# A change to a kernel

A Trainium2 kernel in raw Bass. Each change is traced through the code before it is run; then its result is given, and at the end why.

## The inputs

From the reference program:

~~~python
D_MODEL = 1024
BATCH = 1
SEQ = 512
DEPTH = 1
FOX_HEADS = 8
FOX_HEAD_DIM = 64
FOX_WIDTH = FOX_HEADS * FOX_HEAD_DIM
DIFF_HEADS = 4
DIFF_QK_DIM = 64
DIFF_V_DIM = 2 * DIFF_QK_DIM
DIFF_WIDTH = DIFF_HEADS * DIFF_V_DIM
BRANCH_WIDTH = 512
N_BRANCHES = 2
BLOCK_Q = 128
ROPE_THETA = 10000.0
NORM_EPS = 1e-6
SUBLN_EPS = 1e-5
SPLIT_SIZES = [
    FOX_WIDTH,
    FOX_WIDTH,
    FOX_WIDTH,
    FOX_HEADS,
    FOX_WIDTH,
    DIFF_HEADS * 2 * DIFF_QK_DIM,
    DIFF_HEADS * 2 * DIFF_QK_DIM,
    DIFF_WIDTH,
    DIFF_WIDTH,
    N_BRANCHES * D_MODEL,
]
N_IN = sum(SPLIT_SIZES)
SPLIT_POINTS = [int(v) for v in np.cumsum(SPLIT_SIZES)[:-1]]
MEM_LEN = 256
A_HEADS = 8
A_HEAD_DIM = 64
A_WIDTH = A_HEADS * A_HEAD_DIM
MOBA_BLOCK = 256
MOBA_TOPK = 3
Q_BLOCK = 128
G_HEADS = 4
G_WIDTH = D_MODEL - A_WIDTH
G_HEAD_V = G_WIDTH // G_HEADS
G_KEY_WIDTH = G_WIDTH // 2
G_HEAD_K = G_KEY_WIDTH // G_HEADS
G_GATE_RANK = 16
G_GATE_NORM = 16.0
G_CHUNK = 64
X_HEADS = 4
def setup_inputs(seed=0):
    out = dict(first_inputs(seed))
    for name, value in second_inputs(seed + 1).items():
        if name != "x":
            out[name + "_2"] = value
    return out
def setup_inputs(seed=0):
    import zlib
    import numpy as np
    out = dict(_drawn_inputs(seed))
    spreads = {}
    factors = {'b_gate_2': 3.925,
     'g_norm_2': 4.151,
     'norm_xattn_2': 8.0,
     'norm_mem_2': 8.0,
     'norm_mlp_2': 6.568}
    for name, (base, spread) in spreads.items():
        noise = np.random.default_rng([zlib.crc32(name.encode()), seed]).standard_normal(out[name].shape)
        drawn = base * np.exp(spread * noise) if base else spread * noise
        out[name] = __import__('jax').numpy.asarray(drawn.astype(out[name].dtype))
    for name, factor in factors.items():
        out[name] = (out[name] * factor).astype(out[name].dtype)
    return out
~~~

## The kernel

This version passes the check below. Parts that the changes do not touch are left out, as marked.

~~~python
from contextlib import ExitStack
import math
import numpy as np
import concourse.bass as bass
from concourse import mybir
F32 = mybir.dt.float32
F32R = mybir.dt.float32r
BF16 = mybir.dt.bfloat16
I32 = mybir.dt.int32
ALU = mybir.AluOpType
ACT = mybir.ActivationFunctionType
AX = mybir.AxisListType.X
# ... lines 13 to 124 left out
FILLING = {"fox": [("qa", 2, 0, 4, 2), ("ka", 2, 8, 4, 2), ("za", 0, 16, 5, 4)],
# ... lines 126 to 143 left out
    at = filling_at(attention, m)
# ... lines 145 to 168 left out
def make_plan():
# ... lines 170 to 174 left out
    p.attention("fox_pv", "AD", 32, 1, "fox")
# ... lines 176 to 212 left out
S0 = {"fox": 0, "diff": 32, "moba": 64, "x": 96}
R0 = {"norm1": 0, "fox": 8, "diff": 40, "mix": 56, "moba": 64, "mem": 96, "nx": 100, "x": 108, "nmlp": 124}
H0 = {"norm1": 0, "mix": 4, "mem": 8, "nx": 10, "nmlp": 14}
Q0 = {"norm1": 0, "mix": 4, "mem": 8, "nx": 10, "nmlp": 14, "final": 18}
V0 = {"fox": 0, "diff": 32, "moba": 48, "x": 80}
# ... lines 218 to 239 left out
def two_blocks_kernel(nc, a, out):
# ... lines 241 to 254 left out
    with ExitStack() as ctx:
# ... lines 256 to 268 left out
        def sem(name):
            return ctx.enter_context(nc.semaphore(name))
# ... lines 271 to 273 left out
        B = {}
# ... lines 275 to 279 left out
        B |= region(
            [("q_st", act8, F32R), ("k_hh", act8, F32R), ("k_l", act8, F32R),
# ... lines 282 to 304 left out
            [("pad_t", [P, 2 * T], F32), ("t_lo", [P, 4, T], F32R)],
            [("g_a", [P, 4, PT_COLS], F32), ("g_kd", [P, 2, T], F32), ("pad_k", [P, P_COLS - 2 * T], F32),
             ("g_kx", [P, 2, 3, P], F32)],
            [("s_sq", [P, 4, PT_COLS], F32R)],
            [("pad_q", [P, 4 * PT_COLS + P_COLS], F32), ("q_one", [P, 2, T], F32R)],
            [("pad_b", [P, 4 * PT_COLS + P_COLS], F32), ("bias_a", [P, 9 * 256], F32R)],
            [("h_m2", [P, 2, D], F32), ("gain2", [P, 2, D], F32), ("junk2", [P, D], BF16),
             ("mem_lo", [P, KT, MEM], F32R), ("xpt_hi", [P, 2 * T], F32R), ("xpt_lo", [P, 2 * T], F32R),
             ("xp", [P, NT, MEM], F32)],
            [("pad_n", [P, 4608], F32), ("h_m3", [P, 2, D], F32)],
            [("wd_a", [P, 2, HALF], F32), ("u2", [P, 2, T], F32), ("u3", [P, 2, T], F32),
             ("wd_b", [P, 6, HALF], F32)])
        B |= region(
            [("y_0", [P, NT, T], F32), ("y_1", [P, NT, T], F32)],
            [("gain", [P, 2, D], F32), ("junk", [P, D], BF16), ("junk_y", [P, T], BF16), ("lam_v", [P, 4, HD], F32)],
            [("x_res", [P, NT, D], F32)])
        ident = sb("ident", [P, P], F32)
        flip = sb("flip", [P, P], F32R)
        ones = sb("ones", [P, P], F32)
        ones_r = sb("ones_r", [P, P], F32R)
        bias_c = sb("bias_c", [P, 256], F32R)
        ident_b = sb("ident_b", [P, P], BF16)
        future_b = sb("future_b", [P, P], BF16)
        c_row = sb("c_row", [P, T], F32R)
        b_forget = sb("b_forget", [P, 1], F32)
        g_subln = sb("g_subln", [P, 1], F32)
        b_gate = sb("b_gate", [P, 2], F32)
        g_gain = sb("g_gain", [P, 1], F32)
        rp_table = sb("rp_table", [P, 8], F32)
        lam_d = sb("lam_d", [P, 2], F32)
        lam_e = sb("lam_e", [P, 2], F32)
        neg_lam = sb("neg_lam", [P, 1], F32)
        minus_half = sb("minus_half", [P, 1], F32)
        eps_n = sb("eps_n", [P, 2], F32)
        act_one = sb("act_one", [P, 1], F32)
        sumsq = sb("sumsq", [P, 26, 2], F32)
        var = sb("var", [P, 26], F32)
        rstd = sb("rstd", [P, 26], F32)
        neg_max = sb("neg_max", [P, 112], F32)
        denom = sb("denom", [P, 112], F32)
        rden = sb("rden", [P, 112], F32)
        g_tail = sb("g_tail", [P, 2, NT], F32)
        lin = ctx.enter_context(nc.psum_tensor("lin", [P, 4, T], F32))
        sc = ctx.enter_context(nc.psum_tensor("sc", [P, 2, T], F32))
        tr = ctx.enter_context(nc.psum_tensor("tr", [P, 2, T], F32))
        w_loaded = [sem(f"w_loaded{i}") for i in range(2)]
        w_slot_free = sem("w_slot_free")
        w_hi_s = sem("w_hi_s")
        w_lo_s = sem("w_lo_s")
        ones_made = sem("ones_made")
        gain_rows = sem("gain_rows")
        gain_spread = sem("gain_spread")
        lin_step = sem("lin_step")
        act_evac = sem("act_evac")
        dve_evac = sem("dve_evac")
        consts_made = sem("consts_made")
        small_in = sem("small_in")
        x_in_s = [sem(f"x_in{t}") for t in range(NT)]
        sq_done = sem("sq_done")
        var_done = sem("var_done")
        rstd_done = sem("rstd_done")
        h_ready = sem("h_ready")
        tr_done = sem("tr_done")
        tr_hi = sem("tr_hi")
        tr_lo = sem("tr_lo")
        s_done = sem("s_done")
        s_max = sem("s_max")
        s_exp = sem("s_exp")
        s_rec = sem("s_rec")
        s_norm = sem("s_norm")
        pd_done = sem("pd_done")
        y_norm = sem("y_norm")
        dve_self = sem("dve_self")
        act_self = sem("act_self")
        pool_self = sem("pool_self")
        small_in2 = sem("small_in2")
        gain_in = [sem(f"gain_in{i}") for i in range(6)]
        lam_exp = sem("lam_exp")
        lam_ready = sem("lam_ready")
        lam_times = sem("lam_times")
# ... lines 385 to 390 stand in the diff
        k_empty = sem("k_empty")
        k_twice = sem("k_twice")
        za_silu = sem("za_silu")
        zb_silu = sem("zb_silu")
        ya_gated = sem("ya_gated")
        yb_gated = sem("yb_gated")
        rope_in = sem("rope_in")
        rot_mul = sem("rot_mul")
        rope_done = sem("rope_done")
        rope_hi = sem("rope_hi")
        rope_lo = sem("rope_lo")
        sq_t = sem("sq_t")
        sq_lo = sem("sq_lo")
        sum_t = sem("sum_t")
        sums_read = sem("sums_read")
        root_done = sem("root_done")
        cross_done = sem("cross_done")
        cross_read = sem("cross_read")
        level_done = sem("level_done")
        level_read = sem("level_read")
        pv_done = sem("pv_done")
        pv_read = sem("pv_read")
        y_hi_s = sem("y_hi_s")
        y_lo_s = sem("y_lo_s")
        mg_sum = sem("mg_sum")
        mg_hi = sem("mg_hi")
        mg_lo = sem("mg_lo")
        x_again = [sem(f"x_again{t}") for t in range(NT)]
        post_var = sem("post_var")
        post_root = sem("post_root")
        x1_ready = sem("x1_ready")
        x1_parked = sem("x1_parked")
        x1_back = [sem(f"x1_back{t}") for t in range(NT)]
        gla_in = sem("gla_in")
        gla_const = sem("gla_const")
        beta_ready = sem("beta_ready")
        beta_out = sem("beta_out")
        bias_in = sem("bias_in")
        gla_ln = sem("gla_ln")
        gd_done = sem("gd_done")
        ge_done = sem("ge_done")
        gz_done = sem("gz_done")
        mem_in_s = sem("mem_in_s")
        u_hi_s = sem("u_hi_s")
        u_lo_s = sem("u_lo_s")
        wd_loaded = [sem(f"wd_loaded{i}") for i in range(8)]
        t1_made = sem("t1_made")
        t2_made = [sem(f"t2_made{i}") for i in range(2)]
        t3_made = [sem(f"t3_made{i}") for i in range(2)]
        t4_made = [sem(f"t4_made{i}") for i in range(2)]
        u_square = sem("u_square")
        s_made = sem("s_made")
        m1_copied = sem("m1_copied")
        down_read = sem("down_read")
        gain_copied = sem("gain_copied")
        partial_added = sem("partial_added")
        final_ready = sem("final_ready")
        out_done = sem("out_done")
        def as_f32(ap):
            return ap.bitcast(F32)
        def blocks(buf, slot, i):
            base = buf[:, slot, P * i:P * i + P]
            return bass.AP(base.tensor, base.offset, [list(base.ap[0]), [PT_STRIDE, i + 1], [1, P]])
        def diagonal(buf, slot):
            return buf[:, slot, :].rearrange("p (a b) -> p a b", b=P)[:, 0:13:4, :]
        def queries(place, h):
            return B["qk2"][:, h // 2, 0, h % 2, :] if place == 2 else B["q_st"][:, h, :]
        def keys(place, h):
            return B["qk2"][:, h // 2, 1, h % 2, :] if place == 2 else B["k_hh"][:, h, :]
        def keys_rest(place, h):
            return B["qk2"][:, h // 2, 2, h % 2, :] if place == 2 else B["k_l"][:, h, :]
        def values_of(name):
            return B["v_hl2" if name == "va2" else "v_hl"]
        def place_of(name):
            return 2 if name in ("qa2", "ka2") else 0
        def x_probs(part, h):
            if h % 2 == 0:
                return B["xpt_" + part][:, :].rearrange("p (j q) -> p j q", j=2)
            return B["xq_" + part][:, 0:2, :]
        def y_split(n):
# ... lines 471 to 508 left out
        def raw_ready(engine, u, off=None):
            r = RAW[u]
            engine.wait_ge(w_loaded[r % 2], 16 * (r // 2 + 1) + (off or HERE).half * 8)
        def split_done(engine, u, off=HERE):
            engine.wait_ge(w_lo_s, u + 1 + off.half)
        def slot_free(engine, u, off=None):
# ... lines 515 to 526 left out
        def down_step(it, n, part=1):
# ... lines 528 to 542 left out
        def _(sp):
# ... lines 544 to 574 left out
            for u in range(U["out1"][0], U["mlp"][0]):
# ... lines 576 to 584 left out
                elif u == U["kx"][0]:
                    sp.wait_ge(s_done, S0["moba"] + 32)
# ... lines 587 to 621 left out
                    continue
                cols = slice(0, T) if n == 3 else slice(0, D)
                sp.wait_ge(final_ready, n + 1)
                sp.dma_start(x_out[:, t, cols], B["x_res"][:, t, cols]).then_inc(out_done, 16)
            sp.wait_ge(out_done, 16 * (NT + 1))
            sp.wait_ge(x1_parked, 16 * NT)
            sp.wait_ge(beta_out, 32)
        @block.gpsimd
        def _(pool):
            own = [0]
            def link(ins):
                own[0] += 1
                ins.then_inc(pool_self, 1)
                pool.wait_ge(pool_self, own[0])
            def root(n):
                pool.wait_ge(var_done, n + 1)
                pool.tensor_tensor(rstd[:, n:n + 1], var[:, n:n + 1], minus_half[:, :], ALU.pow)\
                    .then_inc(rstd_done, 1)
            def normalise(v, s, p):
                pool.wait_ge(s_rec, v + 1)
                pool.tensor_scalar(p, p, rden[:, s:s + 1], 1.0, ALU.mult, ALU.mult).then_inc(s_norm, 1)
            pool.memset(ones[:, :], 1.0).then_inc(ones_made, 1)
            pool.wait_ge(ones_made, 1)
            for buf, value in ((ident[:, :], 0.0), (as_f32(ones_r[:, :]), 1.0), (as_f32(flip[:, :]), 0.0), (ident_b[:, :], 0.0),
                               (future_b[:, :], 0.0), (minus_half[:, :], -0.5),
                               (eps_n[:, 0:1], SUBLN_EPS), (eps_n[:, 1:2], EPS)):
                link(pool.memset(buf, value))
            for buf, sign, base in ((ident[:, :], -1, 0), (flip[:, :], 1, 1 - P), (ident_b[:, :], -1, 0)):
                link(pool.affine_select(out=buf, in_=as_f32(buf) if buf.dtype == F32R else buf, compare_op=ALU.not_equal, fill=1.0,
                                        base=base, pattern=[[sign, P]], channel_multiplier=1))
            pool.affine_select(out=future_b[:, :], in_=future_b[:, :], compare_op=ALU.is_ge, fill=FAR, base=0,
                               pattern=[[-1, P]], channel_multiplier=1).then_inc(consts_made, 1)
            for t in range(NT):
                root(N0["norm1"] + t)
            emptied = [0]
            def empty_rows(place, heads):
                for h in heads:
                    other = 64 - 64 * (h % 2)
                    pool.memset(as_f32(keys_rest(place, h)[other:other + 64]), 0.0).then_inc(k_empty, 1)
                    emptied[0] += 1
                    pool.wait_ge(k_empty, emptied[0])
            pool.wait_ge(rstd_done, N0["norm1"] + 4)
            for n in range(2):
                pool.memset(as_f32(B["q_one"][64 - 64 * n:128 - 64 * n, n, :]), 1.0).then_inc(q_ones, 1)
                pool.wait_ge(q_ones, n + 1)
            empty_rows(0, range(8))
            def queries_with_ones(h):
                rows = slice(64 * (h % 2), 64 * (h % 2) + 64)
                pool.wait_ge(act_evac, AN[G["qa"][h // 2]])
                if h >= 2:
                    pool.wait_ge(s_done, S0["fox"] + 4 * (h - 1))
                pool.tensor_copy(B["q_one"][rows, h % 2, :], queries(0, h)[rows]).then_inc(q_copied, 1)
                pool.wait_ge(q_copied, h + 1)
            def keys_twice(n, c):
                for head in range(2):
                    own, other = 64 * head, 64 - 64 * head
                    k = keys(n, 2 * c + head)
                    pool.tensor_copy(k[other:other + 64], k[own:own + 64]).then_inc(k_twice, 1)
                    pool.wait_ge(k_twice, 8 * n + 2 * c + head + 1)
            def keys_of(name, n, c):
                pool.wait_ge(act_evac, AN[G[name][c]])
                keys_twice(n, c)
            def causal_norm(name, keys, place, behind, after_tile=lambda m: None):
                for m in range(32):
                    i, n = m % 4, P * (m % 4 + 1)
                    normalise(V0[name] + m, S0[name] + m, B["p0"][:, P_OFF[i]:P_OFF[i] + n])
                    if m in behind:
                        pool.wait_ge(s_norm, V0[name] + m + 1)
                        keys_of(keys, place, 2 + behind.index(m))
                    after_tile(m)
            for h in range(2):
                queries_with_ones(h)
            pool.wait_ge(c_ready, 1)
            for h in range(8):
                other = 64 - 64 * (h % 2)
                pool.dma_start(keys_rest(0, h)[other:other + 2], c_row[h:h + 33:32, :]).then_inc(c_spread, 16)
            for c in range(2):
                keys_of("ka", 0, c)
            def next_queries(m):
                if m % 4 == 3 and m // 4 + 2 < 8:
# ... lines 702 to 707 stand in the diff
                    pool.wait_ge(rope_in, 32)
                t_b = B["t_b"][:, c % 2, :]
                pool.tensor_tensor(t_b, t_b, B["rope_s"][:, :], ALU.mult).then_inc(rot_mul, 1)
                pool.wait_ge(rot_mul, c + 1)
                if c >= 6:
                    pool.wait_ge(rope_hi, c - 1)
                    keys_twice(1, c - 6)
            for c in range(2, 4):
                pool.wait_ge(rope_hi, c + 5)
                keys_twice(1, c)
            for w in range(16):
                i, n, s = w % 4, P * (w % 4 + 1), S0["diff"] + 2 * w
                pool.wait_ge(s_rec, V0["diff"] + w + 1)
                pool.tensor_scalar(rden[:, s + 1:s + 2], rden[:, s + 1:s + 2], neg_lam[:, :], 1.0, ALU.mult, ALU.mult)\
                    .then_inc(lam_times, 1)
                normalise(V0["diff"] + w, s, B["p0"][:, P_OFF[i]:P_OFF[i] + n])
            pool.wait_ge(y_lo_s, 8)
            pool.dma_start(B["gain"][:, 0, :], row("g_post")).then_inc(gain_in[1], 16)
            pool.dma_start(B["gain"][:, 1, :], row("norm_mix_2")).then_inc(gain_in[2], 16)
            for pair in range(2):
                for t in (2 * pair, 2 * pair + 1):
                    r = N0["post"] + t
                    pool.wait_ge(post_var, t + 1)
                    pool.tensor_tensor(rstd[:, r:r + 1], var[:, r:r + 1], minus_half[:, :], ALU.pow)\
                        .then_inc(post_root, 1)
                for t in (2 * pair, 2 * pair + 1):
                    root(N0["mix"] + t)
            pool.wait_ge(lin_step, ST[G["out1"][7]])
            link(pool.memset(B["g_keep"][:, :], 1.0))
            link(pool.memset(B["g_keep"][:, 0:T:P], 0.0))
            pool.wait_ge(x1_parked, 16 * NT)
            pool.wait_ge(tr_done, R0["mix"] + 8)
            for h in range(4):
                ins = pool.memset(diagonal(B["g_a"], h), 0.0)
            ins.then_inc(gla_const, 1)
            pool.wait_ge(gd_done, 2)
            pool.wait_ge(beta_out, 32)
            empty_rows(2, range(4))
            for c in range(2):
                keys_of("ka2", 2, c)
            pool.wait_ge(pv_done, 4)
            empty_rows(2, range(4, 8))
            causal_norm("moba", "ka2", 2, (12, 21))
            for t in range(2):
                root(N0["mem"] + t)
            for t in range(NT):
                root(N0["nx"] + t)
            for m in range(16):
                normalise(V0["x"] + m, S0["x"] + m, B["xp"][:, m % 4, :])
            for t in range(NT):
                root(N0["nmlp"] + t)
            for it in range(FF_CHUNKS):
                for part in range(2):
                    pool.wait_ge(t1_made, 2 * it + part + 1)
                    pool.wait_ge(wd_loaded[2 * B22 + part], 16 * (it + 1))
                    pool.dma_start(wd(B12, part), wd(B22, part), accum_op=ALU.add).then_inc(t3_made[part], 16)
                for part in range(2):
                    pool.wait_ge(t3_made[part], 16 * (it + 1))
                    split_done(pool, down_half(it, 0, part))
                    pool.dma_start(wd(B11, part), wd(B12, part), accum_op=ALU.add).then_inc(t2_made[part], 16)
                for part in range(2):
                    pool.wait_ge(t2_made[part], 16 * (it + 1))
                    split_done(pool, down_half(it, 2, part))
                    pool.dma_start(wd(B21, part), wd(B11, part), accum_op=ALU.add).then_inc(t4_made[part], 16)
            for n in range(NT):
                root(N0["final"] + n)
        @block.tensor
        def _(pe):
            def bank(g, cols=T):
                return lin[:, g % 4, 0:cols]
            def claim(g, off=HERE):
                k = g - 4
                if k < 0:
                    return
                if "D" in K_[k]:
                    pe.wait_ge(dve_evac, DN[k] + off.dve)
                else:
                    pe.wait_ge(act_evac, AN[k] + off.act)
            def three(o, lh, ll, rh, rl, start, stop):
                pe.matmul(o, lh, rh, start=start, stop=False)
# ... lines 788 to 941 left out
            def stacked_scores(s, place, h, i, extra=None, q_rest=None):
# ... lines 943 to 951 left out
                pe.matmul(o, q, keys_rest(place, h)[:, 0:n], start=False, stop=True).then_inc(s_done, 1)
# ... lines 953 to 1002 left out
                            x_value_quarter(at.group)
                        else:
                            t_product(phase, n0 + at.group, KT * at.part // span, KT * (at.part + 1) // span, hh, hl)
                    if values_head(m) is not None:
                        values(values_head(m))
            pe.wait_ge(ones_made, 1)
            for n in range(WARM):
                pe.matmul(lin[:, 3, 0:P], ones[:, :], ones[:, :], start=True, stop=True)
            pe.wait_ge(gain_in[0], 16)
            pe.wait_ge(gain_rows, 1)
            for j in range(2):
                mm = pe.matmul(sc[:, j, :], ones[0:97, :], B["gain"][0:97, 0, T * j:T * j + T], start=True, stop=True)
            mm.then_inc(gain_spread, 1)
            pe.wait_ge(consts_made, 1)
            hh, hl = B["h_hi"], B["h_lo"]
            for n in range(2 * WARM):
                pe.matmul(lin[:, 3, 0:P], ident_b[:, :], future_b[:, :], start=True, stop=True)
            for t in range(2):
                turn_tile("norm1", t, B["x_m"][:, t, :])
            def value_block(t, q, lo_last=True):
                u, g = U["va"][q], G["va"][0]
                wh, wl = slots(u, 2)
                o, c = bank(g + t), slice(P * t, P * t + P)
                if q == 0:
                    claim(g + t)
                    if t >= 2:
                        pe.wait_ge(tr_lo, norm1_lo((1, 0), (1, 1)))
                pe.wait_ge(w_hi_s, u + 1)
                pe.wait_ge(tr_hi, R0["norm1"] + 2 * t + q // 2 + 1)
                for k in range(2):
                    pe.matmul(o, hh[:, 2 * q + k, c], wh[:, k, :], start=(q == 0 and k == 0), stop=False)
                def by_rest_of_w(last):
                    split_done(pe, u)
                    for k in range(2):
                        mm = pe.matmul(o, hh[:, 2 * q + k, c], wl[:, k, :], start=False, stop=(last and q == 3 and k == 1))
                    return mm
                def by_rest_of_h(last):
                    pe.wait_ge(tr_lo, norm1_lo((t, q // 2)))
                    for k in range(2):
                        mm = pe.matmul(o, hl[:, 2 * q + k, c], wh[:, k, :], start=False, stop=(last and q == 3 and k == 1))
                    return mm
                if lo_last:
                    by_rest_of_w(False)
                    mm = by_rest_of_h(True)
                else:
                    by_rest_of_h(False)
                    mm = by_rest_of_w(True)
                if q == 3 or t == 3:
                    mm.then_inc(lin_step, 1)
            for t in range(2):
                value_block(t, 0)
            for t in range(2):
                value_block(t, 1, lo_last=False)
            turn_tile("norm1", 2, B["x_m"][:, 2, :])
            value_block(2, 0)
            turn_tile("norm1", 3, B["x_m"][:, 3, :])
            value_block(2, 1)
            for q in range(2):
                value_block(3, q)
            for pair in range(2):
                for q in range(2, 4):
                    for t in (2 * pair, 2 * pair + 1):
                        value_block(t, q)
            few_features("fa", hh, hl, (0, 1))
            for name in ("qa", "ka"):
                t_groups(name, 0, 2, hh, hl)
            pe.wait_ge(q_ones, 2)
            pe.wait_ge(k_empty, 8)
            pe.wait_ge(c_spread, 16 * 8)
            def fox_scores(m):
                h, i = m // 4, m % 4
                if i == 0:
                    heads_ready("qa", "ka", h, 0)
                    pe.wait_ge(q_copied, h + 1)
                stacked_scores(S0["fox"] + m, 0, h, i, lambda o, n: mask(o, i), B["q_one"][:, h % 2, P * i:P * i + P])
            def fox_turn(m):
                pe.wait_ge(s_norm, V0["fox"] + m + 1)
                turn_probs(R0["fox"] + m, lambda j: p_tile(m % 4, j), m % 4 + 1)
            attention("fox", 32, fox_scores, fox_turn,
                      lambda h: stacked_values(G["fox_pv"][h], G["va"][3], R0["fox"] + 4 * h + 4, h, values_of("va")))
# ... lines 1083 to 1088 stand in the diff
                    pe.wait_ge(rope_lo, 5 + h)
                    pe.wait_ge(k_twice, 8 + 2 * h + 2)
                for m in range(2):
                    stacked_scores(S0["diff"] + 2 * w + m, 1, 2 * h + m, i, lambda o, n: mask(o, i))
            def diff_turn(w):
                pe.wait_ge(pd_done, w + 1)
                turn_probs(R0["diff"] + w, lambda j: p_tile(w % 4, j), w % 4 + 1)
            def diff_values(h):
                g = G["diff_pv"][h]
                claim(g)
                if h == 0:
                    pe.wait_ge(dve_evac, DN[G["vb"][3]])
                pe.wait_ge(tr_lo, R0["diff"] + 4 * h + 4)
                for j in range(NT):
                    c = slice(T * j, T * j + T - P * j)
                    v = B["v_hl"][:, j, :]
                    mm = three(lin[:, g % 4, P * j:T], v[:, P * h:P * h + P], v[:, T + P * h:T + P * h + P],
                               B["pt_hi"][:, h % 2, c], B["pt_lo"][:, h % 2, c], j == 0, j == NT - 1)
                mm.then_inc(lin_step, 1)
            attention("diff", 16, diff_scores, diff_turn, diff_values)
            t_groups("zb", 3, 4, hh, hl)
            pe.wait_ge(s_exp, S0["diff"] + 32)
            pe.wait_ge(tr_lo, R0["diff"] + 16)
            for h in range(4):
                head_sum(h, B["t_hi"][:, h, :], B["t_lo"][:, h, :], 0)
            with pe.Fori(0, 2) as it:
                off = gate_offsets(it)
                for c in range(2):
                    for n in range(4):
                        gate_group(U["gates"][6 * c + n], G["gates"][8 * c + n], n if c == 0 else None, off)
                    for n in range(2):
                        branch_half(U["gates"][6 * c + 4 + n], G["gates"][8 * c + 4 + 2 * n], off)
            m_quarters("out1", 0, 0, B["m_hi"], B["m_lo"], ready=lambda kh: pe.wait_ge(mg_lo, 4 * kh + 4))
            def first_tiles(q):
                if 1 <= q < 3:
                    turn_tile("mix", q - 1, B["y_m"][:, q - 1, :])
            m_pairs("out1", 4, 4, B["m_hi"], B["m_lo"], first_tiles)
            start_on_half("mix", lambda t: B["y_m"][:, t, :], [("glr", 0), ("qg", 0), ("qg", 1), ("kg", 0)], (2, 3))
            pe.wait_ge(dve_evac, DN[G["glr"][0]])
            pe.wait_ge(gla_in, 48)
            for dt in range(2):
                g = G["gup"][dt]
                claim(g)
                pe.matmul(bank(g), B["g_up"][0:16, P * dt:P * dt + P], B["g_lr"][0:16, :], start=True, stop=True)\
                    .then_inc(lin_step, 1)
            g = G["bias"][0]
            claim(g)
            pe.wait_ge(small_in, 16 * 5)
            pe.matmul(lin[0:8, g % 4, 0:BIAS_COLS], rp_table[0:32, :], B["one_hot"][0:32, :], start=True, stop=True)\
                .then_inc(lin_step, 1)
            t_groups("kg", 1, 2, hh, hl)
            m_quarters("vg", 0, 0, hh, hl)
            def cross_scores(pair, part):
                for n in (4 * pair + 2 * part, 4 * pair + 2 * part + 1):
                    if n >= 4:
                        pe.wait_ge(cross_read, n - 3)
                for c, i in enumerate(((1, 2, 3), (2, 3, 3))[part]):
                    for h in range(2):
                        rows = slice(HD * h, HD * h + HD)
                        kd, kx = B["g_kd"][rows, pair, :], B["g_kx"][rows, pair]
                        own = [kd[:, P * j:P * j + P] for j in range(3)]
                        key = ((own[0], kx[:, 0], kx[:, 1]), (own[1], kx[:, 2], own[2]))[part][c]
                        mm = pe.matmul(sum_bank(2 * part + h)[:, P * c:P * c + P], key,
                                       B["g_qe"][rows, pair, P * i:P * i + P], start=True, stop=True)
                        if c == 2:
                            mm.then_inc(cross_done, 1)
            def level_products(lev):
                if lev < len(LEVELS):
                    pe.wait_ge(gz_done, lev + 2)
                for pair in range(2):
                    heads = (2 * pair, 2 * pair + 1)
                    for h in heads:
                        if lev == 0:
                            pe.wait_ge(cross_read, 5 + h)
                        else:
                            pe.wait_ge(level_read, 4 * (lev - 1) + h + 1)
                    for t in range(NT):
                        c = slice(P * t, P * t + P)
                        for h in heads:
                            rows = slice(HD * (h % 2), HD * (h % 2) + HD)
# ... lines 1169 to 1207 left out
            def moba_scores(m):
# ... lines 1209 to 1216 left out
                stacked_scores(S0["moba"] + m, 2, h, i, extra)
            def moba_turn(m):
                pe.wait_ge(s_norm, V0["moba"] + m + 1)
# ... lines 1220 to 1237 left out
            def x_scores(m):
                h, i = m // 4, m % 4
                s = S0["x"] + m
# ... lines 1241 to 1248 left out
                mm.then_inc(s_done, 1)
            def x_turn(m):
                pe.wait_ge(s_norm, V0["x"] + m + 1)
# ... lines 1252 to 1269 left out
            def mlp_down(it):
                for n, product in enumerate(DOWN):
                    pe.wait_ge(u_lo_s, UP_SPLITS * it + product.splits)
                    if n == 0:
                        if it == 0:
                            pe.wait_ge(s_exp, S0["x"] + 16)
# ... lines 1276 to 1319 left out
        def _(act):
# ... lines 1321 to 1468 left out
            def causal_exps(name, r0):
                def f(m):
# ... lines 1471 to 1473 left out
                    exponentials(S0[name] + m, B["p0"][:, P_OFF[i]:P_OFF[i] + n], n)
# ... lines 1475 to 1495 left out
            def fox_hi(m):
                probs_hi(R0["fox"] + m, m, G["fox_pv"])
# ... lines 1498 to 1512 left out
            attention("fox", 32, fox_hi, causal_exps("fox", R0["fox"]),
# ... lines 1514 to 1525 left out
            for c in range(8):
# ... lines 1527 to 1530 left out
                for quarter in range(4):
                    rows = slice(32 * quarter, 32 * quarter + 32)
                    other = 32 * (quarter ^ 1)
                    ins = act.activation(B["t_b"][rows, c % 2, :], lin[other:other + 32, g % 4, :], ACT.Copy)
# ... lines 1535 to 1544 left out
            def diff_exps(w):
# ... lines 1546 to 1548 left out
                for m, buf in enumerate((B["p0"], B["px"])):
                    exponentials(S0["diff"] + 2 * w + m, buf[:, P_OFF[i]:P_OFF[i] + n], n)
# ... lines 1551 to 1626 left out
            def bias_rows_out():
                act.wait_ge(beta_ready, 1)
                act.dma_start(bias_dram[0:8, :], as_f32(B["beta_hi"][0:8, :])).then_inc(beta_out, 16)
                act.dma_start(bias_dram[8:16, :], as_f32(B["beta_lo"][0:8, :])).then_inc(beta_out, 16)
            def bias_tiles_in():
                act.wait_ge(beta_out, 32)
                with nc.allow_non_contiguous_dma(reason="overlapping rows: entry (p, c) is distance entry 1 + p + c"):
                    first = 0
                    for place in bias_places:
                        n = place.shape[1] // 256
                        src = bass.AP(bias_dram.tensor, first * BIAS_COLS + 1, [[1, P], [BIAS_COLS, n], [1, 256]])
                        act.dma_start(as_f32(place).rearrange("p (h c) -> p h c", h=n), src).then_inc(bias_in, 16)
# ... lines 1639 to 1781 left out
            def x_exps(m):
                if m >= 4:
                    act.wait_ge(tr_done, R0["x"] + m - 3)
                exponentials(S0["x"] + m, B["xp"][:, m % 4, :], MEM)
            def x_hi(m):
# ... lines 1787 to 1790 left out
                if h == 1:
                    act.wait_ge(s_done, S0["x"] + 4)
# ... lines 1793 to 1903 left out
        def _(dve):
# ... lines 1905 to 1940 left out
            def turned_half_lo(name, t, half, hi, lo):
# ... lines 1942 to 1944 left out
                dve.tensor_tensor(lo[:, k, c], turned_bank(r).rearrange("p (b c) -> p b c", b=4),
                                  as_f32(hi[:, k, c]), ALU.subtract).then_inc(tr_lo, 1)
# ... lines 1947 to 1949 left out
            def lo_part(out, x, hi, scale=1.0):
                if scale == 1.0:
                    return dve.tensor_tensor(out, x, as_f32(hi), ALU.subtract)
                return dve.scalar_tensor_tensor(out, x, scale, as_f32(hi), ALU.mult, ALU.subtract)
# ... lines 1954 to 1968 left out
            def row_max(s, n):
                dve.wait_ge(s_done, s + 1)
# ... lines 1971 to 1974 left out
            def probs_lo(r, m):
                h, i = m // 4, m % 4
                dve.wait_ge(tr_hi, r + 1)
                dve.tensor_tensor(blocks(B["pt_lo"], h % 2, i),
                                  tr[:, r % 2, 0:P * (i + 1)].rearrange("p (j c) -> p j c", c=P),
                                  as_f32(blocks(B["pt_hi"], h % 2, i)), ALU.subtract).then_inc(tr_lo, 1)
# ... lines 1981 to 2008 left out
            def causal_max(name):
                return lambda m: row_max(S0[name] + m, P * (m % 4 + 1))
# ... lines 2011 to 2013 left out
            def values_lo(name, tiles=range(NT)):
                for t in tiles:
# ... lines 2016 to 2018 left out
                    dve.tensor_tensor(v[:, :, 1, :], bank(g).rearrange("p (h d) -> p h d", h=8),
                                      as_f32(v[:, :, 0, :]), ALU.subtract).then_inc(dve_evac, 1)
# ... lines 2021 to 2096 left out
            dve.scalar_tensor_tensor(c_row[32:40, :], fc, -1.0, as_f32(c_row[0:8, :]), ALU.mult, ALU.subtract)\
# ... lines 2098 to 2105 left out
            def fox_lo(m):
                probs_lo(R0["fox"] + m, m)
# ... lines 2108 to 2117 left out
            attention("fox", 32, causal_max("fox"), fox_lo,
                      lambda m: invert(S0["fox"] + m), stacked_out("fox_pv", fox_tmp), fox_fill, lambda end: 3,
# ... lines 2120 to 2153 left out
            def diff_max(w):
                for m in range(2):
                    row_max(S0["diff"] + 2 * w + m, P * (w % 4 + 1))
            def diff_invert(w):
                s = S0["diff"] + 2 * w
                dve.wait_ge(s_exp, s + 2)
                dve.reciprocal(rden[:, s:s + 2], denom[:, s:s + 2]).then_inc(s_rec, 1)
            def difference(w):
                i, s = w % 4, S0["diff"] + 2 * w
                c = slice(P_OFF[i], P_OFF[i] + P * (i + 1))
                dve.wait_ge(lam_times, w + 1)
                dve.wait_ge(s_norm, V0["diff"] + w + 1)
# ... lines 2166 to 2196 left out
            with dve.Fori(0, 2) as it:
                off = gate_offsets(it)
                for c in range(2):
                    for n in range(4):
                        next_lo("gates", 6 * c + n, off)
                    for n in range(2):
# ... lines 2203 to 2213 left out
                        dve.tensor_tensor(B["m_lo"][:, tile, :], B["t_c"][:, n:n + 1, :],
                                          as_f32(B["m_hi"][:, tile, :]), ALU.subtract).then_inc(mg_lo, 1)
# ... lines 2216 to 2399 left out
            def moba_invert(m):
                invert(S0["moba"] + m)
# ... lines 2402 to 2491 left out
            def x_lo(m):
# ... lines 2493 to 2495 left out
                dve.tensor_tensor(lo, tr[:, r % 2, 0:MEM].rearrange("p (j c) -> p j c", j=2), as_f32(hi),
# ... lines 2497 to 2516 left out
            attention("x", 16, lambda m: row_max(S0["x"] + m, MEM), x_lo, lambda m: invert(S0["x"] + m), x_out_lo,
# ... lines 2518 to 2691 left out
~~~

## The check

Each version is built for the chip and then run in the instruction-level simulator with its race detector on. The run must end, and the outputs must be finite and agree with the reference within bounds. A version can fail by a data race, a semaphore race, a deadlock, NaN or inf, wrong values, a read of memory that it has not written, or a refusal by the build. The simulator fills memory that was never written with NaN and refuses most reads of bytes that still belong to an earlier tile.

## Change 1, to the kernel above

~~~diff
--- before.py
+++ after.py
@@ -385,6 +385,7 @@
         fa_ln = sem("fa_ln")
         c_ready = sem("c_ready")
         c_spread = sem("c_spread")
+        c_cleared = sem("c_cleared")
         q_ones = sem("q_ones")
         q_copied = sem("q_copied")
         rg_silu = sem("rg_silu")
@@ -702,6 +703,11 @@
                     pool.wait_ge(s_norm, V0["fox"] + m + 1)
                     queries_with_ones(m // 4 + 2)
             causal_norm("fox", "ka", 0, (12, 16), next_queries)
+            pool.wait_ge(s_done, S0["fox"] + 32)
+            for n in range(2):
+                other = 64 - 64 * n
+                pool.memset(as_f32(B["k_l"][other:other + 2, n:8:2, :]), 0.0).then_inc(c_cleared, 1)
+                pool.wait_ge(c_cleared, n + 1)
             for c in range(8):
                 pool.wait_ge(act_evac, AN[G["qb"][0] + c])
                 if c == 0:
@@ -1083,6 +1089,7 @@
             for name in ("qb", "kb"):
                 t_groups(name, 0, 4, hh, hl)
             m_quarters("vb", 0, 0, hh, hl)
+            pe.wait_ge(c_cleared, 2)
             def diff_scores(w):
                 h, i = w // 4, w % 4
                 if i == 0:
~~~

### Trace

1. The hunks.
- Hunk 1: a new semaphore `c_cleared`.
- Hunk 2 (Pool): after `causal_norm("fox", ...)`, a wait `s_done >= S0["fox"] + 32`, then two memsets of `B["k_l"][other:other + 2, n:8:2, :]` to 0.0, each followed by a wait on `c_cleared`.
- Hunk 3 (PE): `pe.wait_ge(c_cleared, 2)` after `m_quarters("vb", ...)`, before the diff attention.

2. Semaphore count. The printed `sem(...)` calls come to roughly 110, so one more stays far below the 256 per core that the Trainium skill ("Trainium Kernel Development and Optimization") gives. `c_cleared` has one incrementer, Pool, with +1 twice. Pool waits for 1, then 2, each directly behind its memset, so only one increment can meet each value. PE waits for 2, the final value.

3. Bytes written. `keys_rest(place, h)` is `B["k_l"][:, h, :]` for places 0 and 1.
- n = 0: `other` = 64, partitions 64 and 65, heads 0, 2, 4, 6.
- n = 1: `other` = 0, partitions 0 and 1, heads 1, 3, 5, 7.

These are the rows the DMA fills: `keys_rest(0, h)[other:other + 2]` with `other = 64 - 64 * (h % 2)`, from `c_row`. `empty_rows(0, range(8))` zeroed `[other:other + 64]` of the same heads earlier.

4. Operand legality. The output is SBUF, Pool writes it as fp32 through `as_f32`, dim 0 carries two partitions starting at 64 or 0, and the head step of 2 stays inside the partition row (heads up to 7 of `act8`, read as 8 by `range(8)`). Nothing is allocated.

5. Is the wait on `s_done` reachable and exact? Each `stacked_scores` ends in a matmul on `keys_rest(place, h)[:, 0:n]` with `.then_inc(s_done, 1)`. Fox makes 32 of them, m = 0..31, reaching 32 = `S0["diff"]`. Pool arrives after `normalise` of m = 31, which waited `s_rec >= 32`; the `q_copied` and `k_twice` increments that fox scores need all lie earlier in Pool's program (`next_queries` issues h = 7 at m = 23). Increment 33 comes from `diff_scores`, now behind `c_cleared >= 2`, so the value stands at 32 until the memsets finish.

6. Write after read on `k_l`. Fox scores read head h at m = 4h..4h+3: head 0 gives `s_done` 1..4, head 7 gives 29..32. The increment sits on the reading matmul, and the Trainium skill ("PSUM — Partial Sum Buffer") states that matmuls complete in program order and that engine-attached updates fire on completion. `s_done >= 32` covers all fox reads.

7. Write after write against the DMA. The eight DMAs add 16 each to `c_spread`. Pool never waits on it, so is the memset ordered after them? PE executes `pe.wait_ge(c_spread, 16 * 8)`, the full total, before the first fox score; `s_done` 32 follows that, and Pool waits on it. The chain DMA, PE, Pool is complete. The earlier `empty_rows` memsets are closed by `pool.wait_ge(k_empty, emptied[0])`.

8. Deadlock through the new PE wait? PE stops after the qb, kb and vb groups. Pool needs only `s_done >= 32` to pass the memsets, and PE produced that before. Pool's next wait, `act_evac >= AN[G["qb"][0] + c]`, comes after the memsets and depends on qb groups that PE issued before its new wait. No cycle forms.

9. Read after write by the diff scores. w = 0 reads `k_l` heads 0 and 1, w = 15 heads 6 and 7, all behind `c_cleared >= 2`.

10. Does another engine write these rows for the diff keys? The lines that write `k_l` after the rope (DVE 2120 to 2153) are left out. The printed lines bound the timing: `rope_hi` and `rope_lo` follow `rot_mul`, which Pool increments from `pool.tensor_tensor(t_b, t_b, B["rope_s"], ...)`, and that instruction is issued after `pool.wait_ge(c_cleared, 2)`. A writer that consumes the rotated product is therefore ordered after both memsets. `keys_twice(1, ...)` writes `k_hh`, a different buffer.

11. Values. Diff queries come from `q_st` with no `q_one`, so the last matmul contracts `q` against all 128 rows of `k_l`. In the passing version the two rows held `c_row` values or a later overwrite, and the result agreed with the reference. With zeros, the rows either are overwritten in the same way (step 10) or add nothing to the score; the reference's diff scores use no forget term. The zeros bring no NaN. MoBA uses `qk2` at place 2, untouched.

12. Weighing. No printed line yields a fault certain on any schedule. The riskiest new access is the memset over rows that PE read and the DMA wrote; `pool.wait_ge(s_done, S0["fox"] + 32)` closes it. The remaining risk is an unprinted writer or overlay of `k_l` in the region around the qb/kb evacuations, which would show as a data race. The forecast is a pass.

Verdict before the run: it passes the check (chance of passing: 85 in 100).

### Result

The version failed with a data race.

~~~text
RaceCondition: Serialization hazard (Pool instruction with Q7 core 4 writing SBUF partitions 64-79 then Pool instruction with Q7 core 0 writing SBUF partitions 64-79): the earlier instruction is Pool instruction #88 and engine Pool is only synchronized with Pool instructions through #85 when the current instruction issues; two Q7 cores both reading, or both writing, the same 16 SBUF partitions at the same time can corrupt data and hang the Pool engine (seen on trn2 hardware). Make the Pool engine wait for the earlier instruction's completion before it issues the current one.
Earlier instruction:
I-764 :  PL TensorScalarPtr wait:S[s_rec]>=32 out=[dt.float32@p0_set+768:[[1280, 128], [1, 512]]] in=[dt.float32@p0_set+768:[[1280, 128], [1, 512]], dt.float32@rden_set+31:[[112, 128], [1, 1]], 1] op0=AluOpType.mult reverse0=False op1=AluOpType.mult reverse1=False apply_transpose=False is_tensor_scalar_addr=False is_scalar_tensor_tensor=False is_tensor_tensor_scan=False negate_second_output=False  update:S[s_norm]++1
Current instruction:
I-766 :  PL Memset wait:S[s_done]>=32 out=[dt.float32@k_l_set+262144:[[4096, 2], [1024, 4], [1, 512]]] mode=Const constant=0  update:S[c_cleared]++1
~~~

## Trying a fix

I-764 is the `normalise` of m = 31: it waits `s_rec` >= 32, reads `rden` column 31 and adds to `s_norm`. It covers 128 partitions from 0, so Q7 core 4 writes 64-79. I-766 is change 1's first memset (n = 0), starting at partition 64, so core 0 writes there. The buffers differ; the clash is between cores. `next_queries` last waits on `s_norm` at m = 23, and `s_done` >= 32 counts matmuls that precede this normalise. Pool is known complete only through #85, while I-764 is #88. The repair must wait for that normalise: `s_norm` >= `V0["fox"] + 32`, once, before both memsets. The second memset starts at 0 and already follows `c_cleared` >= 1. The older copies inside `causal_norm` have such an `s_norm` wait.

~~~diff
--- before.py
+++ after.py
@@ -705,4 +705,5 @@
             causal_norm("fox", "ka", 0, (12, 16), next_queries)
             pool.wait_ge(s_done, S0["fox"] + 32)
+            pool.wait_ge(s_norm, V0["fox"] + 32)
             for n in range(2):
                 other = 64 - 64 * n
~~~

The 32 fox normalises bring `s_norm` to exactly 32, and the next increment comes from Pool's own diff loop, after this wait. The wait therefore covers #88, needs nothing that follows it in Pool's program, and cannot deadlock. No semaphore or memory is added. What remains is a second fault that the first one hid, such as a left-out writer of `k_l` that is not ordered against the memsets; the rope chain makes that unlikely. Chance of passing: 88 in 100.

The patched version passed the check.

The run confirms that the added wait removes the reported hazard and that no second fault shows in the simulator; the patched version was not run on a chip. The patch cures the fault: Pool now issues the first memset only once I-764 is complete. It gives up only the overlap of those two instructions. The change's memsets and its PE wait stay in full, and no other printed place needs mending.

## Why change 1 failed

The deciding rule is the message's: two Q7 cores must not both write, or both read, the same 16 partitions at once, even in different buffers. The Trainium skill ("GPSIMD Engine Reference") adds that consecutive Pool instructions are no barrier between cores. Before the change the `t_b` multiply over all partitions came next; like the normalise it starts at partition 0, so the same core serves the same partitions in both. On trn2 such overlaps have corrupted data and hung the engine; whether these two meet depends on timing.

The trace in hindsight. No step ordered the memset against the Pool instruction before it. Step 5 stood there: "Pool arrives after `normalise` of m = 31, which waited `s_rec >= 32`". It took arrival in Pool's program as enough and never asked whether that `normalise` had completed. Steps 6 and 7 traced only accesses to the bytes of `k_l`, and step 4 passed "two partitions starting at 64 or 0" on legality alone.

The printed code showed the pattern beyond the copies in the loop: the `q_one` memset at partition 64 follows `pool.wait_ge(rstd_done, N0["norm1"] + 4)`, a wait on what Pool itself had just issued.

Step 2's "roughly 110" is low: the printed calls give 125 with `c_cleared`, taking NT as 4, still below 256. Step 12's "No printed line yields a fault certain on any schedule" missed that the printed `normalise` and the new memset are already the reported pair, with no wait for the first one's completion. The risk in step 12, an unprinted writer of `k_l`, was not the fault; the patched version keeps those lines and no such race was reported.

To carry over. When a change adds a Pool instruction, compare the start partitions of its operands with those of the Pool instructions around it. Where two instructions both read, or both write, the same 16 partitions through different Q7 cores, Pool must know that the earlier one is complete before it issues the later one, even when the buffers differ. A wait on another engine's semaphore serves only if its increment follows that completion.
